# Two-layer residual trunk: gated FFNs around an mLSTM and a Mamba mixer

A Trainium2 kernel in Tile, and a series of changes to it. Each change is traced through the code, then its result is given.

`trunk` carries 512 tokens through two layers, each an FFN, a mixer and a second FFN; the mixer is `Mlstm` in the first layer and `Mamba` in the second. Projection weights arrive by DMA on the sync queue, are split into high and low F32R parts, and feed TensorE three matmuls per product, while ScalarE and VectorE evacuate PSUM and do most of the elementwise work. Working tiles come from 52 single-buffer SBUF slots and PSUM tiles from four rotating `mm` buffers and four `aux` banks; `Slots` hands out the SBUF slots and the `aux` banks in code order. `weave` and `spread` interleave generators so that projections run between the steps of a mixer, and Tile derives all semaphores from the tile accesses.

## The inputs

The reference program's inputs, by name, type and shape:

~~~text
x: float32 [1, 512, 1024]
c: float32 [1, 1024]
ada_w: float32 [2, 1024, 9216]
ada_b: float32 [2, 9216]
norm_pre: float32 [2, 3, 1024]
norm_post: float32 [2, 3, 1024]
ffn_w1: float32 [2, 2, 1024, 2816]
ffn_w3: float32 [2, 2, 1024, 2816]
ffn_w2: float32 [2, 2, 2816, 1024]
ml_w_in: float32 [1, 1024, 3080]
ml_b_gate: float32 [1, 8]
ml_norm_w: float32 [1, 1024]
ml_w_out: float32 [1, 1024, 1024]
mb_w_in: float32 [1, 1024, 5152]
mb_conv_w: float32 [1, 4, 3072]
mb_conv_b: float32 [1, 3072]
mb_dt_bias: float32 [1, 32]
mb_A_log: float32 [1, 32]
mb_D: float32 [1, 32]
mb_norm_w: float32 [1, 2048]
mb_w_out: float32 [1, 2048, 1024]
~~~

## The kernel

This version passes the check below.

~~~python
from contextlib import ExitStack, nullcontext
from itertools import chain
import concourse.bass as bass
import concourse.tile as tile
from concourse import mybir
from concourse.masks import make_identity
from concourse._compat import with_exitstack
F32 = mybir.dt.float32
F32R = mybir.dt.float32r
BF16 = mybir.dt.bfloat16
AF = mybir.ActivationFunctionType
ALU = mybir.AluOpType
P = 128
T = 512
D = 1024
ND = D // P
FF = 2816
NF = FF // P
NSUB = 3
DEPTH = 2
EPS = 1e-6
FULL = (0, T)
HA = (0, T // 2)
HB = (T // 2, T)
NT = T // P
LOG1P = [1.0, -0.49999892711639404, 0.33329710364341736, -0.24951615929603577,
         0.1966327428817749, -0.1526966691017151, 0.10543623566627502,
         -0.05637361481785774, 0.019542528316378593, -0.0031760570127516985]
W2_TAIL = 5
F_STAG = 4
KQ_STAG = 5
WOUT_0 = 3
WOUT_M = 6
START_W = (0,1,3)
START_ACT = 1
START_N = 1
START_C = (1,1,1,1,1,1,1,1)
N_SLOTS = 52
ADA_END = 20
ADA_R = (2,3,3,2)
@with_exitstack
def trunk(ctx: ExitStack, tc: tile.TileContext, i: dict, out: bass.AP):
    nc = tc.nc
    pool = lambda name, bufs=1, **k: ctx.enter_context(tc.tile_pool(name=name, bufs=bufs, **k))
    const = pool("const")
    xp = pool("xp")
    hmp = pool("hmp", 16)
    ygp = pool("ygp", 4)
    slp = pool("slp")
    rawp = pool("rawp", 4)
    whp = pool("whp", 3)
    wlp = pool("wlp", 3)
    accp = pool("accp", 1)
    smallp = pool("smallp", 4)
    mm = pool("mm", 4, space=bass.MemoryType.PSUM)
    aux = pool("aux", space=bass.MemoryType.PSUM)
    act = nc.scalar.activation
    tt = nc.vector.tensor_tensor
    ts = nc.vector.tensor_scalar
    stt = nc.vector.scalar_tensor_tensor
    matmul = nc.tensor.matmul
    class Slots:
        def __init__(self, pl, tag, n):
            self.pl, self.tag = pl, tag
            self.free_, self.used = list(range(n)), {}
        def get(self, dt, name, cols=T):
            k = self.free_.pop(0)
            t = self.pl.tile([P, cols], dt, tag=f"{self.tag}{k}", name=name)
            self.used[id(t)] = (k, t)
            return t
        def free(self, *tiles):
            for t in tiles:
                self.free_.append(self.used.pop(id(t))[0])
    slots, banks = Slots(slp, "s", N_SLOTS), Slots(aux, "a", 4)
    def slot(dt=F32, name="sl", cols=T):
        return slots.get(dt, name, cols)
    free = slots.free
    def ps_mm():
        return mm.tile([P, T], F32, tag="mm", name="mm")
    def ps_aux():
        return banks.get(F32, "aux")
    done_ps = banks.free
    def load_const(name):
        ap = i[name]
        t = const.tile(list(ap.shape), F32, name="c_" + name)
        nc.sync.dma_start(t, ap)
        return t
    c_in = load_const("c")
    x = []
    for t in range(NT):
        x.append(xp.tile([P, D], F32, name=f"x{t}"))
    ada_b = load_const("ada_b")
    n_pre = load_const("norm_pre")
    eps_t = const.tile([P, 1], F32, name="eps_t")
    nc.vector.memset(eps_t, EPS)
    ones = const.tile([P, P], F32, name="ones")
    nc.vector.memset(ones, 1.0)
    ident = const.tile([P, P], F32, name="ident")
    make_identity(nc, ident)
    ones_b = const.tile([P, 1], BF16, name="ones_b")
    nc.vector.memset(ones_b, 1.0)
    ones_r = const.tile([P, P], F32R, name="ones_r")
    nc.gpsimd.tensor_copy(ones_r, ones)
    mask = const.tile([P, T], F32, name="mask")
    nc.gpsimd.memset(mask, 1.0)
    mask_v = mask.rearrange("p (c t) -> p c t", t=P)
    nc.gpsimd.affine_select(out=mask_v, in_=mask_v, compare_op=ALU.is_ge, fill=0.0, base=0,
                            pattern=[[0, 4], [1, P]], channel_multiplier=-1)
    sel_f = const.tile([64, 32], F32, name="sel_f")
    nc.gpsimd.tensor_tensor(sel_f, ident[0:64, 0:32], ident[0:64, 32:64], ALU.add)
    sel = const.tile([64, 32], F32R, name="sel")
    nc.gpsimd.tensor_copy(sel, sel_f)
    csil = const.tile([P, ND], F32, name="csil")
    act(csil, c_in, AF.Silu)
    def unit(src, n=1024, hold=False, soon=True):
        raw = rawp.tile([P, 1024], F32, tag="raw", name="raw")
        nc.sync.dma_start(raw[:, :n], src)
        if hold:
            step = T
            his = [slot(F32R, "wh") for _ in range(-(-n // T))]
            los = [slot(F32R, "wl") for _ in range(-(-n // T))]
        else:
            step = 1024
            his = [whp.tile([P, 1024], F32R, tag="wh", name="wh")]
            los = [wlp.tile([P, 1024], F32R, tag="wl", name="wl")]
        with tc.high_priority() if soon else nullcontext():
            for q, (hi, lo) in enumerate(zip(his, los)):
                a, b = q * step, min(q * step + step, n)
                act(hi[:, :b - a], raw[:, a:b], AF.Copy)
                tt(lo[:, :b - a], raw[:, a:b], hi[:, :b - a].bitcast(F32), ALU.subtract)
        def part(a, w):
            q = a // step
            c = slice(a - q * step, a - q * step + w)
            return his[q][:, c], los[q][:, c]
        part.tiles = his + los if hold else []
        return part
    def mm3(ps, stat, mov, first, last):
        matmul(ps, stat[0], mov[0], start=first, stop=False)
        matmul(ps, stat[0], mov[1], start=False, stop=False)
        matmul(ps, stat[1], mov[0], start=False, stop=last)
    def split(dst_h, dst_l, src):
        act(dst_h, src, AF.Copy)
        tt(dst_l, src, dst_h.bitcast(F32), ALU.subtract)
    A, SH, G = {}, {}, {}
    adaq, ready = [], []
    def ada_kind(l, s, kind):
        st = {}
        def step(kc):
            raw = rawp.tile([P, 1024], F32, tag="raw", name="raw")
            nc.sync.dma_start(raw, i["ada_w"][l * 9 + s * 3 + kind - 2, kc])
            if kc == 0:
                st["acc"] = accp.tile([P, 1024], F32, tag="acc", name="acc")
                ts(st["acc"], raw, csil[:, 0:1], None, ALU.mult)
            else:
                stt(st["acc"], raw, csil[:, kc:kc + 1], st["acc"], ALU.mult, ALU.add)
            if kc == ND - 1:
                acc = st["acc"]
                if kind == 2:
                    parts = []
                    for c in range(2):
                        parts.append((slot(F32R, "adah"), slot(F32R, "adal")))
                        split(*parts[c], acc[:, c * T:(c + 1) * T])
                    ready.append(lambda: gate_rows(parts))
                else:
                    parts = [slot(BF16, "adas", 1024) for _ in range(3)]
                    act(parts[0], acc, AF.Copy)
                    tt(acc, acc, parts[0], ALU.subtract)
                    act(parts[1], acc, AF.Copy)
                    tt(parts[2], acc, parts[1], ALU.subtract)
                    ready.append(lambda: columns(parts))
        def columns(parts):
            ps = ps_aux()
            for j in range(ND):
                for q in range(3):
                    matmul(ps[:, j:j + 1], parts[q][:, j * P:(j + 1) * P], ones_b, start=q == 0, stop=q == 2)
            n0 = (l * 3 + s) * ND
            c0 = kind * DEPTH * NSUB * ND + n0
            r = const.tile([P, ND], F32, name=f"mod{l}{s}{kind}")
            tt(r, ps[:, :ND], ada_b[:, c0:c0 + ND], ALU.add)
            free(*parts)
            done_ps(ps)
            if kind == 0:
                SH[l, s] = r
            else:
                stt(r, r, 1.0, n_pre[:, n0:n0 + ND], ALU.add, ALU.mult)
                A[l, s] = r
        def gate_rows(parts):
            G[l, s] = []
            for c in range(2):
                rows = []
                for name in ("gate_b", "norm_post"):
                    rows.append(slot(name="row"))
                    nc.sync.dma_start(rows[-1], i[name][l * 3 + s:l * 3 + s + 1, c * T:(c + 1) * T].to_broadcast([P, T]))
                ps = ps_aux()
                for q, t in enumerate(parts[c]):
                    matmul(ps, ones_r, t, start=q == 0, stop=q == 1)
                g = slot(name="grow")
                tt(g, ps, rows[0], ALU.add)
                stt(g, g, 0.5 if s != 1 else 1.0, rows[1], ALU.mult, ALU.mult)
                G[l, s].append(g)
                free(*rows, *parts[c])
                done_ps(ps)
        for kc in range(ND):
            adaq.append(lambda kc=kc: step(kc))
    def settle():
        while ready:
            ready.pop(0)()
    def pump(n):
        settle()
        for _ in range(min(n, len(adaq))):
            adaq.pop(0)()
    for l in range(DEPTH):
        for s in range(NSUB):
            for kind in (1, 0, 2)[0 if l or s else 2:]:
                ada_kind(l, s, kind)
    def newton(out, r0, v):
        tt(v, v, r0, ALU.mult)
        tt(v, v, r0, ALU.mult)
        stt(out, v, 1.5, r0, ALU.add, ALU.mult)
    def rstat(src, scale):
        ps = ps_aux()
        matmul(ps, ones, src, start=True, stop=True)
        v = slot(name="v")
        act(src, ps, AF.Abs_reciprocal_sqrt, scale=scale, bias=eps_t)
        ts(v, ps, -0.5 * scale, -0.5 * EPS, ALU.mult, ALU.add)
        done_ps(ps)
        newton(src, src, v)
        free(v)
        return src
    def rcol(ss, more=None):
        st = smallp.tile([P, 4], F32, tag="rc", name="rc")
        r0, v, w, r = (st[:, q:q + 1] for q in range(4))
        if more is not None:
            ts(r, ss, more, 1.0 / D, ALU.add, ALU.mult)
        else:
            ts(r, ss, 1.0 / D, None, ALU.mult)
        act(r0, r, AF.Abs_reciprocal_sqrt, bias=eps_t)
        ts(v, r, EPS, -0.5, ALU.add, ALU.mult)
        ts(w, v, r0, r0, ALU.mult, ALU.mult)
        ts(r, w, 1.5, r0, ALU.add, ALU.mult)
        return r
    def sq_add(ss, src):
        if ss is None:
            ss = slot(name="ss")
            act(ss, src, AF.Square)
            return ss
        q = slot(name="sq")
        act(q, src, AF.Square)
        tt(ss, ss, q, ALU.add)
        free(q)
        return ss
    class Pre:
        def __init__(self, l, s):
            self.l, self.s = l, s
            self.hm = [[hmp.tile([P, T], F32R, tag="hm", name="hm") for _ in range(ND)] for _ in range(2)]
            self.pt = None
        def tok(self, t, scr):
            st = smallp.tile([P, 2], F32, tag="st", name="st")
            act(scr, x[t], AF.Square, accum_out=st[:, 0:1])
            r = rcol(st[:, 0:1])
            ts(scr, x[t], r, None, ALU.mult)
            if t % 2 == 0:
                self.pt = [ps_aux() for _ in range(ND // 2)]
            for d in range(ND):
                o = (d % 2) * 256 + (t % 2) * P
                nc.tensor.transpose(self.pt[d // 2][:, o:o + P], scr[:, d * P:(d + 1) * P], ident)
            if t % 2:
                self.half(HB if t == 3 else HA)
        def half(self, sl):
            a, b = sl
            for d in range(ND):
                src = self.pt[d // 2][:, (d % 2) * 256:(d % 2) * 256 + 256]
                A_, S_ = A[self.l, self.s][:, d:d + 1], SH[self.l, self.s][:, d:d + 1]
                v = slot(name="hv")
                ts(v[:, :256], src, A_, S_, ALU.mult, ALU.add)
                act(self.hm[0][d][:, a:b], src, AF.Identity, scale=A_, bias=S_)
                tt(self.hm[1][d][:, a:b], v[:, :256], self.hm[0][d][:, a:b].bitcast(F32), ALU.subtract)
                free(v)
            done_ps(*self.pt)
    raw0 = {}
    def load_first(kind, d, w):
        raw0[kind, d] = [slot(name="a0") for _ in range(2 * w)]
        for q, t in enumerate(raw0[kind, d]):
            o = d * D + q * T
            nc.sync.dma_start(t, i["ada_0"][kind, :, o:o + T])
    def ada_first(d, w):
        raws = [raw0.pop((kind, d)) for kind in (1, 0)]
        acc = slot(name="acc0")
        blk = lambda t, kc: t[:, kc * P:(kc + 1) * P]
        run = mod0[:, P * (1 + d % 2):P * (2 + d % 2)]
        ts(run, blk(raws[0][0], 0), csil[:, 0:1], None, ALU.mult)
        for kc in range(1, ND):
            stt(acc[:, :P] if kc == ND - 1 else run, blk(raws[0][kc // 4], kc % 4), csil[:, kc:kc + 1], run,
                ALU.mult, ALU.add)
        matmul(mod0[:, d:d + 1], acc[:, :P], ones[:, 0:1], start=True, stop=True)
        for q in range(2):
            v = raws[1][q].rearrange("p (k e) -> p k e", e=P)
            nc.gpsimd.tensor_tensor(v, v, csil[:, 4 * q:4 * q + 4].unsqueeze(2).to_broadcast([P, 4, P]), ALU.mult)
        t = raws[1][0]
        nc.gpsimd.tensor_tensor(t, t, raws[1][1], ALU.add)
        n = 4
        while n > START_N:
            n //= 2
            nc.gpsimd.tensor_tensor(t[:, :n * P], t[:, :n * P], t[:, n * P:2 * n * P], ALU.add)
        for k in range(n):
            matmul(mod0[:, ND + d:ND + d + 1], blk(t, k), ones[:, 0:1], start=k == 0, stop=k == n - 1)
        free(acc, *raws[0], *raws[1])
        cs = slice(d, d + w)
        a, b = A[0, 0][:, cs], SH[0, 0][:, cs]
        if w == 1:
            ts(a, mod0[:, cs], ab1[:, cs], n_pre[:, cs], ALU.add, ALU.mult)
        else:
            tt(a, mod0[:, cs], ab1[:, cs], ALU.add)
            tt(a, a, n_pre[:, cs], ALU.mult)
        tt(b, mod0[:, ND + d:ND + d + w], ada_b[:, cs], ALU.add)
    def new_yg():
        return [ygp.tile([P, D], F32, tag="yg", name="yg") for _ in range(NT)]
    class Start(Pre):
        def __init__(self):
            Pre.__init__(self, 0, 0)
        def tok(self, t, scr):
            st = smallp.tile([P, 2], F32, tag="st", name="st")
            act(scr, x[t], AF.Square, accum_out=st[:, 0:1])
            r = rcol(st[:, 0:1])
            ts(scr, x[t], r, None, ALU.mult)
        def chunk(self, d, w, xn):
            for kind in (1, 0):
                load_first(kind, d, w)
            pss = []
            for e in range(d, d + w):
                ps = ps_aux()
                for t in range(NT):
                    nc.tensor.transpose(ps[:, t * P:(t + 1) * P], xn[t][:, e * P:(e + 1) * P], ident)
                pss.append(ps)
                if len(pss) == 1:
                    ada_first(d, w)
                A_, S_ = A[0, 0][:, e:e + 1], SH[0, 0][:, e:e + 1]
                v = slot(name="hv")
                act(self.hm[0][e], ps, AF.Identity, scale=A_, bias=S_)
                if START_ACT:
                    act(v, ps, AF.Identity, scale=A_, bias=S_)
                else:
                    ts(v, ps, A_, S_, ALU.mult, ALU.add)
                tt(self.hm[1][e], v, self.hm[0][e].bitcast(F32), ALU.subtract)
                free(v)
                done_ps(ps)
    class Post:
        def __init__(self, l, s, nxt=None, yg=None):
            settle()
            self.yg = yg or new_yg()
            self.nxt = nxt
            self.pre = None
            self.ssq = smallp.tile([P, 2 * NT], F32, tag="ssq", name="ssq")
            self.grow = G[l, s]
        def evac(self, t, c, src):
            q = slot(name="sq")
            cs = slice(c * T, (c + 1) * T)
            act(q, src, AF.Square, accum_out=self.ssq[:, 2 * t + c:2 * t + c + 1])
            tt(self.yg[t][:, cs], src, self.grow[c], ALU.mult)
            free(q)
        def finish(self, t):
            r = rcol(self.ssq[:, 2 * t:2 * t + 1], self.ssq[:, 2 * t + 1:2 * t + 2])
            stt(x[t], self.yg[t], r, x[t], ALU.mult, ALU.add)
            if t == NT - 1:
                free(*self.grow)
            if self.nxt is None:
                nc.sync.dma_start(out[t], x[t])
                return
            if self.pre is None:
                self.pre = Pre(*self.nxt)
            self.pre.tok(t, self.yg[t])
    def proj(ps, wt, hm, sl, m=P):
        a, b = sl
        for k in range(ND):
            mm3(ps[:m, a:b], wt(k * m, m), (hm[0][k][:, a:b], hm[1][k][:, a:b]), k == 0, k == ND - 1)
    def out_main(y, units, acts, first, last):
        n = len(units)
        for u, src in enumerate(units):
            wt = unit(src)
            for e in range(2):
                ah, al = acts[2 * u + e]
                for t in range(NT):
                    c = slice(t * P, (t + 1) * P)
                    mm3(y[t], (ah[:, c], al[:, c]), wt(e * T, T), first and u == 0 and e == 0,
                        last and u == n - 1 and e == 1)
    def out_tail(ys, groups, first, done):
        held = [[unit(src, hold=True) for src in units] for units, _ in groups]
        for t in range(NT):
            c = slice(t * P, (t + 1) * P)
            for q, ((units, acts), wts) in enumerate(zip(groups, held)):
                p = ys[q][t]()
                n = len(acts)
                for k, (ah, al) in enumerate(acts):
                    mm3(p, (ah[:, c], al[:, c]), wts[k // 2]((k % 2) * T, T), first and k == 0, k == n - 1)
                    if t == NT - 1:
                        if k % 2:
                            free(*wts[k // 2].tiles)
                        if q == len(groups) - 1:
                            free(ah, al)
                done(t, p)
    def out_proj(units, acts, tail, post):
        n = len(acts) // 2
        y = [ps_aux() for _ in range(NT)]
        out_main(y, [units[0, u] for u in range(n)], acts, True, True)
        for t in range(NT):
            post.evac(t, 0, y[t])
            done_ps(y[t])
        y = [ps_mm() for _ in range(NT)]
        m = n - tail
        out_main(y, [units[1, u] for u in range(m)], acts[:2 * m], True, False)
        for a in acts[:2 * m]:
            free(*a)
        def done(t, p):
            post.evac(t, 1, p)
            post.finish(t)
        out_tail([[lambda t=t: y[t] for t in range(NT)]],
                 [([units[1, u] for u in range(m, n)], acts[2 * m:])], m == 0, done)
    class Ffn:
        def __init__(self, l, h):
            self.l, self.h, self.s = l, h, 2 * h
            self.g, self.w = {}, {}
        def weights(self, f, hold=False):
            self.w[f] = [unit(i["w13"][self.l, self.h, f, q], hold=hold, soon=not hold) for q in range(2)]
        def tile_in(self, f, sl, hm, p=None):
            a, b = sl
            if f not in self.w:
                self.weights(f)
            p = p or [ps_mm(), ps_mm()]
            for q in range(2):
                proj(p[q], self.w[f][q], hm, sl)
            if f not in self.g:
                self.g[f] = (slot(F32R, "gh"), slot(F32R, "gl"))
            gh, gl = self.g[f]
            s = slot(name="s")
            act(s[:, a:b], p[0][:, a:b], AF.Silu)
            tt(s[:, a:b], s[:, a:b], p[1][:, a:b], ALU.mult)
            split(gh[:, a:b], gl[:, a:b], s[:, a:b])
            free(s)
            if b == T:
                for w in self.w[f]:
                    free(*w.tiles)
        def first(self, hm):
            for f in range(F_STAG):
                self.weights(f, f > 0)
            for f in range(F_STAG):
                self.tile_in(f, HA, hm)
            for f in range(F_STAG):
                self.tile_in(f, HB, hm)
        def rest(self, hm, start, rate):
            for f in range(start, NF):
                self.tile_in(f, FULL, hm)
                if f < ADA_END:
                    pump(rate)
        def outp(self, post):
            out_proj(i["w2"][self.l, self.h], [self.g[f] for f in range(NF)], W2_TAIL, post)
    def softplus_tail(x, bias, n):
        te, ta = slot(name="e"), slot(name="lacc")
        e, acc = te[:n], ta[:n]
        act(e, x, AF.Abs, bias=bias)
        act(e, e, AF.Exp, scale=-1.0)
        ts(acc, e, LOG1P[-1], None, ALU.mult)
        for c in LOG1P[-2::-1]:
            stt(acc, acc, c, e, ALU.add, ALU.mult)
        free(te)
        return ta
    def split_rows(src):
        t = slot(F32R, "rows")
        act(t[0:32], src, AF.Copy)
        tt(t[32:64], src, t[0:32].bitcast(F32), ALU.subtract)
        return t
    def pick(h):
        return sel[:, h:h + 1].to_broadcast([64, P])
    class Mlstm:
        def __init__(self):
            self.k, self.q, self.og, self.w, self.h, self.vt = {}, {}, {}, {}, {}, {}
            self.hs = [None] * ND
        def gates(self, sl, hm):
            a, b = sl
            if a == 0:
                self.ig, self.fg = slot(name="ig"), slot(name="fg")
                self.w["g"] = unit(i["ml_wg"], ND * 64)
            ps = ps_mm()
            proj(ps, self.w["g"], hm, sl, 64)
            act(self.ig[0:32, a:b], ps[0:32, a:b], AF.Identity, bias=ml_bi)
            act(self.fg[0:32, a:b], ps[32:64, a:b], AF.Copy)
        def kq(self, j, sl, hm, hold=False):
            a, b = sl
            dst = self.k if j < 4 else self.q
            if j % 4 not in dst:
                dst[j % 4] = slot(name="kq")
                self.w[j] = unit(i["ml_wkq"][j], hold=hold, soon=not hold)
            ps = ps_mm()
            proj(ps, self.w[j], hm, sl)
            act(dst[j % 4][:, a:b], ps[:, a:b], AF.Copy, scale=P ** -0.5 if j < 4 else 1.0)
            if b == T:
                free(*self.w[j].tiles)
        def first(self, hm):
            order = (0, 4, 1, 5, 2, 6, 3, 7)
            for sl in (HA, HB):
                self.gates(sl, hm)
                for n in range(KQ_STAG):
                    self.kq(order[n], sl, hm, n > 0)
            for j in order[KQ_STAG:]:
                self.kq(j, FULL, hm)
        def rows(self):
            ig, fg = self.ig[0:32], self.fg[0:32]
            acc = softplus_tail(fg, ml_bf, 32)
            ts(fg, fg, ml_bf, 0.0, ALU.add, ALU.min)
            tt(fg, fg, acc[0:32], ALU.subtract)
            tb = slot(name="b")
            b, row_ones = tb[0:32], acc[0:32]
            nc.gpsimd.memset(row_ones, 1.0)
            nc.vector.tensor_tensor_scan(b, row_ones, fg, 0.0, ALU.mult, ALU.add)
            free(acc)
            tt(ig, ig, b, ALU.subtract)
            m = fg
            nc.vector.tensor_tensor_scan(m, ig, ig, 0.0, ALU.max, ALU.max)
            ts(m, m, -1.0, None, ALU.mult)
            tt(b, m, b, ALU.subtract)
            self.nM = split_rows(m)
            self.nm = split_rows(b)
            ps = ps_aux()
            for c in range(4):
                nc.tensor.transpose(ps[:, c * 32:(c + 1) * 32], ig[:, c * P:(c + 1) * P], ident[0:32, 0:32])
            self.naT = const.tile([P, P], F32, name="ml_naT")
            ts(self.naT, ps[:, :P], -1.0, None, ALU.mult)
            done_ps(ps)
            free(self.ig, self.fg, tb)
        def v(self, h, hm):
            ws = [unit(i["ml_wv"][h, u]) for u in range(2)]
            self.vt[h] = []
            for u in range(2):
                ps = ps_mm()
                for w in range(2):
                    t0 = (2 * u + w) * P
                    for k in range(ND):
                        mm3(ps[:, w * 256:(w + 1) * 256],
                            (hm[0][k][:, t0:t0 + P], hm[1][k][:, t0:t0 + P]),
                            ws[k // 4]((k % 4) * 256, 256), k == 0, k == ND - 1)
                self.vt[h].append(slot(name="v"))
                act(self.vt[h][u], ps, AF.Copy)
                yield
        def head(self, h):
            k, q, vt = self.k[h], self.q[h], self.vt[h]
            pm = ps_aux()
            matmul(pm, pick(h), self.nM[0:64], start=True, stop=True)
            st = []
            for c in range(4):
                t = slot(name="st")
                act(t[:, c * P:], pm[:, c * P:], AF.Relu, scale=-1.0, bias=self.naT[:, c * 32 + h:c * 32 + h + 1])
                act(t[:, c * P:], t[:, c * P:], AF.Exp, scale=-1.0)
                nc.gpsimd.affine_select(out=t[:, c * P:(c + 1) * P], in_=t[:, c * P:(c + 1) * P], compare_op=ALU.is_ge,
                                        fill=0.0, base=0, pattern=[[1, P]], channel_multiplier=-1)
                st.append(t)
            done_ps(pm)
            yield
            for c in range(4):
                ps = ps_aux()
                matmul(ps[:, c * P:], k[:, c * P:(c + 1) * P], q[:, c * P:], start=True, stop=True)
                tt(st[c][:, c * P:], ps[:, c * P:], st[c][:, c * P:], ALU.mult)
                done_ps(ps)
            free(k, q)
            yield
            sums = slot(name="sums")
            act(sums[:, :P], st[0][:, :P], AF.Copy)
            tt(sums[:, P:], st[0][:, P:], st[1][:, P:], ALU.add)
            for c in (2, 3):
                tt(sums[:, c * P:], sums[:, c * P:], st[c][:, c * P:], ALU.add)
            den, num = ps_aux(), [ps_aux(), ps_aux()]
            for j in range(2):
                for c in range(4):
                    o = (c % 2) * 256 + j * P
                    matmul(num[j][:, c * P:], vt[c // 2][:, o:o + P], st[c][:, c * P:], start=c == 0, stop=c == 3)
            matmul(den, ones, sums, start=True, stop=True)
            free(sums)
            free(*st, *vt)
            pn = ps_aux()
            matmul(pn, pick(h), self.nm[0:64], start=True, stop=True)
            em = slot(name="em")
            act(em, pn, AF.Exp)
            done_ps(pn)
            stt(em, den, -1.0, em, ALU.mult, ALU.max)
            tt(em, den, em, ALU.max)
            nc.vector.reciprocal(em, em)
            yield
            ss = None
            hs = []
            for j in range(2):
                t = slot(name="h")
                tt(t, num[j], em, ALU.mult)
                ss = sq_add(ss, t)
                hs.append(t)
            done_ps(den, *num)
            r = rstat(ss, 1.0 / 256)
            for j in range(2):
                d = 2 * h + j
                stt(hs[j], hs[j], ml_nw[:, d:d + 1], r, ALU.mult, ALU.mult)
            free(em, r)
            self.h[h] = hs
        def gate(self, h):
            for j in range(2):
                d = 2 * h + j
                t = self.h[h][j]
                stt(t, self.og[d], 1.0, t, ALU.add, ALU.mult)
                self.hs[d] = (slot(F32R, "hh"), slot(F32R, "hl"))
                split(self.hs[d][0], self.hs[d][1], t)
                free(t, self.og[d])
        def o(self, d, hm):
            ps = ps_mm()
            proj(ps, unit(i["ml_wo"][d]), hm, FULL)
            self.og[d] = slot(name="og")
            act(self.og[d], ps, AF.Tanh, scale=0.5)
        def outp(self, post):
            out_proj(i["ml_wout"], self.hs, 4, post)
    class Mamba:
        def __init__(self):
            self.gz, self.w, self.bc, self.xs, self.y = {}, {}, {}, {}, {}
        def dt(self, sl, hm):
            a, b = sl
            if a == 0:
                self.dtr = slot(name="dtr")
                self.w["dt"] = unit(i["mb_wdt"], ND * 32)
            ps = ps_mm()
            proj(ps, self.w["dt"], hm, sl, 32)
            act(self.dtr[0:32, a:b], ps[0:32, a:b], AF.Copy)
        def rows(self):
            dt = self.dtr[0:32]
            acc = softplus_tail(dt, mb_dtb, 32)
            ts(dt, dt, mb_dtb, 0.0, ALU.add, ALU.max)
            tt(dt, dt, acc[0:32], ALU.add)
            row_mask = acc[0:32]
            nc.gpsimd.memset(row_mask, 1.0)
            nc.gpsimd.memset(row_mask[:, 0:T:P], 0.0)
            ta, tw = slot(name="a"), slot(name="ws")
            a, w = ta[0:32], tw[0:32]
            ts(w, dt, mb_A, None, ALU.mult)
            nc.vector.tensor_tensor_scan(a, row_mask, w, 0.0, ALU.mult, ALU.add)
            free(acc)
            self.ar = split_rows(a)
            al = const.tile([32, 4], F32, name="al")
            nc.vector.tensor_copy(al, a[:, P - 1:T:P])
            for c in range(4):
                act(w[:, c * P:(c + 1) * P], a[:, c * P:(c + 1) * P], AF.Exp, scale=-1.0, bias=al[:, c:c + 1])
            tt(w, w, dt, ALU.mult)
            el = const.tile([32, 4], F32, name="el")
            act(el, al, AF.Exp)
            ed = const.tile([32, P], F32, name="ed")
            for c in range(4):
                ts(ed[:, c * 32:(c + 1) * 32], ident[0:32, 0:32], el[:, c:c + 1], None, ALU.mult)
            ps = ps_aux()
            matmul(ps[:, :P], ones[0:32, :], ed, start=True, stop=True)
            for q, src in enumerate((a, dt, w)):
                for c in range(4):
                    nc.tensor.transpose(ps[:, (q + 1) * P + c * 32:(q + 1) * P + (c + 1) * 32],
                                        src[:, c * P:(c + 1) * P], ident[0:32, 0:32])
            self.cols = slot(name="cols")
            act(self.cols, ps, AF.Copy)
            done_ps(ps)
            free(self.dtr, ta, tw)
        def z(self, g, j, sl, hm, hold=False):
            a, b = sl
            if a == 0:
                self.gz[g, j] = slot(name="gz")
                self.w["z", g, j] = unit(i["mb_wz"][g * 4 + j], hold=hold, soon=not hold)
            ps = ps_mm()
            proj(ps, self.w["z", g, j], hm, sl)
            th = slot(name="th")
            act(th[:, a:b], ps[:, a:b], AF.Tanh, scale=0.5)
            stt(self.gz[g, j][:, a:b], th[:, a:b], 1.0, ps[:, a:b], ALU.add, ALU.mult)
            free(th)
            if b == T:
                free(*self.w["z", g, j].tiles)
        def conv(self, ch, hm, ps=None):
            if ps is None:
                ps = ps_mm()
                proj(ps, unit(i["mb_wx"][ch]), hm, FULL)
            w = lambda k: mb_cw[:, ch * 4 + k:ch * 4 + k + 1]
            t = slot(name="cv")
            act(t, ps, AF.Identity, scale=w(3), bias=mb_cb[:, ch:ch + 1])
            for k in (2, 1, 0):
                s = 3 - k
                stt(t[:, s:], ps[:, :T - s], w(k), t[:, s:], ALU.mult, ALU.add)
            th = slot(name="th")
            act(th, t, AF.Tanh)
            stt(t, th, 1.0, t, ALU.add, ALU.mult)
            free(th)
            return t
        def first(self, hm):
            self.ps = [None, None]
            for sl in (HA, HB):
                a, b = sl
                self.dt(sl, hm)
                for j in range(4):
                    self.z(0, j, sl, hm, j > 0)
                for q in range(2):
                    if a == 0:
                        self.w["bc", q] = unit(i["mb_wx"][16 + 4 * q], hold=True, soon=False)
                        self.ps[q] = ps_mm()
                    proj(self.ps[q], self.w["bc", q], hm, sl)
                    if a:
                        free(*self.w["bc", q].tiles)
            self.bc[0] = [self.conv(16 + 4 * q, hm, self.ps[q]) for q in range(2)]
        def bcx(self, g, hm):
            if g > 0:
                self.bc[g] = []
                for q in range(2):
                    self.bc[g].append(self.conv(16 + 4 * q + g, hm))
                    yield
            self.xs[g] = []
            for j in range(4):
                self.xs[g].append(self.conv(g * 4 + j, hm))
                yield
        def zs(self, g, hm):
            for j in range(4):
                self.z(g, j, FULL, hm)
                yield
        def ssm(self, g):
            (Bf, Cf), xs, cols = self.bc[g], self.xs[g], self.cols
            col = lambda q, c: cols[:, q * P + c * 32 + g * 8:q * P + c * 32 + g * 8 + 8]
            ps = ps_aux()
            for c in range(4):
                cs = slice(c * P, (c + 1) * P)
                matmul(ps[:, cs], Bf[:, cs], Cf[:, cs], start=True, stop=True)
            gs = slot(name="gs")
            tt(gs, ps, mask, ALU.mult)
            done_ps(ps)
            ps = ps_aux()
            for c in range(4):
                nc.tensor.transpose(ps[:, c * P:(c + 1) * P], Bf[:, c * P:(c + 1) * P], ident)
            bt = slot(name="bt")
            act(bt, ps, AF.Copy)
            done_ps(ps)
            free(Bf)
            yield
            v8 = lambda ap: ap.rearrange("p (h e) -> p h e", e=64)
            b8 = lambda ap: ap.unsqueeze(2).to_broadcast([P, 8, 64])
            xdt, state = [], [None]
            for c in range(4):
                ps = ps_aux()
                for j in range(4):
                    nc.tensor.transpose(ps[:, j * P:(j + 1) * P], xs[j][:, c * P:(c + 1) * P], ident)
                t = slot(name="xdt")
                tt(v8(t), v8(ps), b8(col(2, c)), ALU.mult)
                xdt.append(t)
                if c < 3:
                    w = slot(name="xw")
                    tt(v8(w), v8(ps), b8(col(3, c)), ALU.mult)
                    done_ps(ps)
                    ps = ps_aux()
                    matmul(ps, bt[:, c * P:(c + 1) * P], w, start=True, stop=True)
                    free(w)
                    t = slot(name="state")
                    if c == 0:
                        act(t, ps, AF.Copy)
                    else:
                        tt(v8(t), v8(state[c]), b8(col(0, c)), ALU.mult)
                        tt(t, t, ps, ALU.add)
                    state.append(t)
                done_ps(ps)
                yield
            free(bt)
            tp = slot(F32R, "pair")
            pair = tp[0:64]
            nc.vector.tensor_copy(pair.rearrange("p (h e) -> p h e", e=64),
                                  sel_f[:, g * 8:g * 8 + 8].unsqueeze(2).to_broadcast([64, 8, 64]))
            for j in range(4):
                yp = ps_aux()
                for e in range(2):
                    hh = 2 * j + e
                    h = g * 8 + hh
                    pa = ps_aux()
                    matmul(pa, pick(h), self.ar[0:64], start=True, stop=True)
                    w = slot(name="w")
                    for c in range(4):
                        act(w[:, c * P:(c + 1) * P], pa[:, c * P:(c + 1) * P], AF.Relu, scale=-1.0,
                            bias=cols[:, P + c * 32 + h:P + c * 32 + h + 1])
                    act(w, w, AF.Exp, scale=-1.0)
                    done_ps(pa)
                    tt(w, w, gs, ALU.mult)
                    for c in range(4):
                        matmul(yp[e * 64:(e + 1) * 64, c * P:(c + 1) * P], xdt[c][:, hh * 64:(hh + 1) * 64],
                               w[:, c * P:(c + 1) * P], start=True, stop=True)
                    free(w)
                    yield
                pa, yi = ps_aux(), ps_aux()
                matmul(pa[:, P:], pair[:, j * P:(j + 1) * P], self.ar[0:64, P:], start=True, stop=True)
                ea = slot(name="ea")
                act(ea[:, P:], pa[:, P:], AF.Exp)
                for c in range(1, 4):
                    matmul(yi[:, c * P:(c + 1) * P], state[c][:, j * P:(j + 1) * P], Cf[:, c * P:(c + 1) * P],
                           start=True, stop=True)
                tt(ea[:, P:], yi[:, P:], ea[:, P:], ALU.mult)
                y = xs[j]
                stt(y, y, mb_D[:, g * 4 + j:g * 4 + j + 1], yp, ALU.mult, ALU.add)
                tt(y[:, P:], y[:, P:], ea[:, P:], ALU.add)
                done_ps(pa, yi, yp)
                free(ea)
                yield
            free(gs, Cf, tp, *xdt, *state[1:])
        def gated(self, g):
            ss = None
            ys = self.xs[g]
            for j in range(4):
                tt(ys[j], ys[j], self.gz[g, j], ALU.mult)
                free(self.gz[g, j])
                ss = sq_add(ss, ys[j])
            r = rstat(ss, 1.0 / (4 * 512))
            self.y[g] = []
            for j in range(4):
                stt(ys[j], ys[j], mb_nw[:, g * 4 + j:g * 4 + j + 1], r, ALU.mult, ALU.mult)
                yh, yl = slot(F32R, "yh"), slot(F32R, "yl")
                split(yh, yl, ys[j])
                self.y[g].append((yh, yl))
                free(ys[j])
            free(r)
        def wout(self, *gs):
            for c in range(2):
                y = [ps_mm() for _ in range(NT)]
                for g in gs:
                    for u in range(2):
                        out_main(y, [i["mb_wout"][g, c, u]], self.y[g][2 * u:2 * u + 2], g == gs[0] and u == 0,
                                 g == gs[-1] and u == 1)
                        if c:
                            for a in self.y[g][2 * u:2 * u + 2]:
                                free(*a)
                        if g != gs[-1] or u == 0:
                            yield
                for t in range(NT):
                    dst = self.yacc[t][:, c * T:(c + 1) * T]
                    if gs[0] == 0:
                        act(dst, y[t], AF.Copy)
                    else:
                        tt(dst, dst, y[t], ALU.add)
                yield
        def outp(self, post):
            g = 3
            cnt = [0]
            def done(t, p):
                c = cnt[0] % 2
                cnt[0] += 1
                dst = self.yacc[t][:, c * T:(c + 1) * T]
                tt(dst, dst, p, ALU.add)
                post.evac(t, c, dst)
                if c:
                    post.finish(t)
            out_tail([[ps_mm] * NT] * 2,
                     [([i["mb_wout"][g, c, u] for u in range(2)], self.y[g]) for c in range(2)], True, done)
    def weave(main, *others):
        rest = chain(*others)
        for _ in main:
            next(rest, None)
        for _ in rest:
            pass
    def spread(main, n, rest, m):
        done = 0
        for k, _ in enumerate(main):
            while done * n < (k + 1) * m and done < m:
                next(rest, None)
                done += 1
    f00, f01, f10, f11 = (Ffn(l, h) for l in range(2) for h in range(2))
    ml, mb = Mlstm(), Mamba()
    p = Start()
    xn = new_yg()
    for t in range(NT):
        nc.sync.dma_start(x[t], i["x"][t])
        p.tok(t, xn[t])
    A[0, 0], SH[0, 0] = (const.tile([P, ND], F32, name=f"mod00{q}") for q in range(2))
    ab1 = const.tile([P, ND], F32, name="ab1")
    ts(ab1, ada_b[:, DEPTH * NSUB * ND:DEPTH * NSUB * ND + ND], 1.0, None, ALU.add)
    mod0, p2 = ps_aux(), [ps_aux(), ps_aux()]
    d = 0
    for n, w in enumerate(START_C):
        p.chunk(d, w, xn)
        d += w
        if n in START_W:
            f = START_W.index(n)
            f00.weights(f, f > 0)
    done_ps(mod0)
    for f in range(3):
        f00.tile_in(f, FULL, p.hm, p2 if f == 2 else None)
    done_ps(*p2)
    ml_bi = load_const("ml_bi")
    ml_bf = load_const("ml_bf")
    ml_nw = load_const("ml_nw")
    mb_dtb = load_const("mb_dtb")
    mb_A = load_const("mb_A")
    mb_cw = load_const("mb_cw")
    mb_cb = load_const("mb_cb")
    mb_D = load_const("mb_D")
    mb_nw = load_const("mb_nw")
    for t in (ml_nw, mb_cw, mb_cb, mb_nw):
        nc.gpsimd.tensor_scalar(t, t, 0.5, None, ALU.mult)
    act(mb_A, mb_A, AF.Exp)
    nc.gpsimd.tensor_scalar(mb_A, mb_A, -1.0, None, ALU.mult)
    f00.rest(p.hm, 3, ADA_R[0])
    post = Post(0, 0, (0, 1))
    f00.outp(post)
    hm = post.pre.hm
    ml.first(hm)
    ml.rows()
    for _ in ml.v(0, hm):
        pass
    def os(*ds):
        for d in ds:
            ml.o(d, hm)
            pump(2)
            yield
    weave(ml.head(0), ml.v(1, hm), os(0, 1))
    weave(ml.head(1), ml.v(2, hm), os(2, 3))
    weave(ml.head(2), ml.v(3, hm), os(4, 5))
    weave(ml.head(3), os(6, 7))
    for h in range(4):
        ml.gate(h)
    free(ml.nM, ml.nm)
    post = Post(0, 1, (0, 2))
    ml.outp(post)
    f01.first(post.pre.hm)
    f01.rest(post.pre.hm, F_STAG, ADA_R[1])
    post = Post(0, 2, (1, 0))
    f01.outp(post)
    f10.first(post.pre.hm)
    f10.rest(post.pre.hm, F_STAG, ADA_R[2])
    post = Post(1, 0, (1, 1))
    f10.outp(post)
    hm = post.pre.hm
    mb.first(hm)
    mb.rows()
    for _ in mb.bcx(0, hm):
        pass
    mb.yacc = new_yg()
    for g in range(3):
        others = [mb.zs(g, hm)] if g else []
        others += [mb.wout(0)] if g == WOUT_0 else []
        others.append(mb.bcx(g + 1, hm))
        weave(mb.ssm(g), *others)
        mb.gated(g)
    rest = chain(mb.zs(3, hm), mb.wout(*range(1 if WOUT_0 < 3 else 0, 3)))
    spread(mb.ssm(3), 17, rest, WOUT_M)
    mb.gated(3)
    for _ in rest:
        pass
    free(mb.ar, mb.cols)
    post = Post(1, 1, (1, 2), mb.yacc)
    mb.outp(post)
    f11.first(post.pre.hm)
    f11.rest(post.pre.hm, F_STAG, ADA_R[3])
    f11.outp(Post(1, 2))
def _layout(inputs):
    import numpy as np
    c = lambda a: np.ascontiguousarray(a)
    g = {k: np.asarray(v) for k, v in inputs.items()}
    def stat(w, m=P):
        k, n = w.shape[-2:]
        w = w.reshape(w.shape[:-2] + (k // P, P, n // m, m))
        x = w.ndim
        w = w.transpose(tuple(range(x - 4)) + (x - 2, x - 3, x - 4, x - 1))
        return c(w.reshape(w.shape[:-2] + (-1,)))
    def mov(w):
        k = w.shape[-2]
        w = w.reshape(w.shape[:-2] + (k // 256, 2, P, 2, T))
        x = w.ndim
        w = w.transpose(tuple(range(x - 5)) + (x - 2, x - 5, x - 3, x - 4, x - 1))
        return c(w.reshape(w.shape[:-2] + (-1,)))
    def cols(a):
        return c(a.reshape(-1, P).T)
    r = {}
    r["x"] = c(g["x"][0].reshape(NT, P, D))
    r["c"] = cols(g["c"][0])
    ada = g["ada_w"].reshape(DEPTH, ND, P, 9, D).transpose(0, 3, 1, 2, 4).reshape(DEPTH * 9, ND, P, D)
    r["ada_w"] = c(ada[2:])
    first = ada[:2].transpose(0, 2, 1, 3)
    cuts = [sum(START_C[:n]) * P for n in range(len(START_C) + 1)]
    r["ada_0"] = c(np.concatenate([first[..., a:b].reshape(2, P, -1) for a, b in zip(cuts, cuts[1:])], axis=2))
    b = g["ada_b"].reshape(DEPTH * NSUB, 3, D)
    r["ada_b"] = cols(b[:, :2].transpose(1, 0, 2))
    r["gate_b"] = c(b[:, 2])
    r["norm_pre"] = cols(g["norm_pre"])
    r["norm_post"] = c(g["norm_post"].reshape(DEPTH * NSUB, D))
    r["w13"] = c(np.stack([stat(g["ffn_w1"]), stat(g["ffn_w3"])], axis=3))
    r["w2"] = mov(g["ffn_w2"])
    w = g["ml_w_in"][0]
    gate = np.zeros((D, 64), np.float32)
    gate[:, 0:4] = w[:, 3072:3076]
    gate[:, 32:36] = w[:, 3076:3080]
    r["ml_wg"] = stat(gate, 64)[0]
    r["ml_wkq"] = stat(np.concatenate([w[:, 512:1024], w[:, 0:512]], axis=1))
    r["ml_wv"] = c(stat(w[:, 1024:2048], 256).reshape(4, P, 2, 1024).transpose(0, 2, 1, 3))
    r["ml_wo"] = stat(w[:, 2048:3072])
    b = np.zeros((32, 1), np.float32)
    b[0:4, 0] = g["ml_b_gate"][0, 0:4]
    r["ml_bi"] = b
    b = np.zeros((32, 1), np.float32)
    b[0:4, 0] = g["ml_b_gate"][0, 4:8]
    r["ml_bf"] = b
    r["ml_nw"] = cols(g["ml_norm_w"][0])
    r["ml_wout"] = mov(g["ml_w_out"][0])
    w = g["mb_w_in"][0]
    r["mb_wz"] = stat(w[:, 0:2048])
    r["mb_wx"] = stat(w[:, 2048:5120])
    r["mb_wdt"] = stat(w[:, 5120:5152], 32)[0]
    r["mb_cw"] = c(g["mb_conv_w"][0].reshape(4, 24, P).transpose(2, 1, 0).reshape(P, 96))
    r["mb_cb"] = cols(g["mb_conv_b"][0])
    r["mb_dtb"] = c(g["mb_dt_bias"][0].reshape(32, 1))
    r["mb_A"] = c(g["mb_A_log"][0].reshape(32, 1))
    r["mb_D"] = cols(np.repeat(g["mb_D"][0], 64))
    r["mb_nw"] = cols(g["mb_norm_w"][0])
    r["mb_wout"] = mov(g["mb_w_out"][0].reshape(4, 512, D))
    return r
def kernel(**inputs):
    import numpy as np
    import concourse.bacc as bacc
    from concourse.bass_utils import run_bass_kernel_spmd
    nc = bacc.Bacc("TRN2", target_bir_lowering=False, num_devices=1, dynamic_dma_scratch_size=1024)
    arrays, aps = {}, {}
    for name, a in _layout(inputs).items():
        arrays[f"in_{name}"] = a
        aps[name] = nc.dram_tensor(f"in_{name}", a.shape, mybir.dt.from_np(a.dtype), kind="ExternalInput").ap()
    out = nc.dram_tensor("out_x", (NT, P, D), F32, kind="ExternalOutput").ap()
    with tile.TileContext(nc) as tc:
        trunk(tc, aps, out)
    r = run_bass_kernel_spmd(nc, [arrays], core_ids=[0])
    return np.asarray(r.results[0]["out_x"]).reshape(1, T, D)
~~~

## The check

Each version is built for the chip and then run in the instruction-level simulator with its race detector on. The run must end, and the outputs must be finite and agree with the reference within bounds. A version can fail by a data race (a PSUM bank conflict among them), a semaphore race, a deadlock, NaN or inf, wrong values, a read of memory that it has not written, or a refusal by the build. The simulator fills memory that was never written with NaN and refuses most reads of bytes that still belong to an earlier tile. Tile gives a tile its slot at its first write; tiles of one tag take their slots in the order in which the code first writes them, while other ready work may be reordered; a deadlock over slots is found when the kernel is built.

## Change 1, to the kernel above

~~~diff
--- before.py
+++ after.py
@@ -561,18 +561,15 @@
                 done_ps(ps)
             free(k, q)
             yield
-            sums = slot(name="sums")
-            act(sums[:, :P], st[0][:, :P], AF.Copy)
-            tt(sums[:, P:], st[0][:, P:], st[1][:, P:], ALU.add)
-            for c in (2, 3):
-                tt(sums[:, c * P:], sums[:, c * P:], st[c][:, c * P:], ALU.add)
             den, num = ps_aux(), [ps_aux(), ps_aux()]
-            for j in range(2):
-                for c in range(4):
-                    o = (c % 2) * 256 + j * P
-                    matmul(num[j][:, c * P:], vt[c // 2][:, o:o + P], st[c][:, c * P:], start=c == 0, stop=c == 3)
-            matmul(den, ones, sums, start=True, stop=True)
-            free(sums)
+            for c in range(4):
+                for j in range(3):
+                    if j == 0:
+                        lhs, dst = ones, den
+                    else:
+                        o = (c % 2) * 256 + (j - 1) * P
+                        lhs, dst = vt[c // 2][:, o:o + P], num[j - 1]
+                    matmul(dst[:, c * P:], lhs, st[c][:, c * P:], start=c == 0, stop=c == 3)
             free(*st, *vt)
             pn = ps_aux()
             matmul(pn, pick(h), self.nm[0:64], start=True, stop=True)
~~~

In `head`, the `sums` tile is dropped and `den` is accumulated over the four `st` tiles, in matmuls interleaved with those into `num`. Two things are to be checked: whether the `start` flags of `den`, `num[0]` and `num[1]` leave one another's partial sums intact, and whether the shrinking ranges `c * P:` add into each column of `den` exactly the `st` values that `sums` held.

`den`, `num[0]` and `num[1]` are three separate `ps_aux()` tiles of 512 fp32 columns, which is 2 KiB per partition, one whole bank each. The Trainium skill's page "PSUM — Partial Sum Buffer" states that a matmul opening a group clears the written bits of its own 2 KiB bank and of no other. Each bank receives one `start=True`, at c = 0, over all 512 columns and 128 partitions; c = 1, 2 and 3 then add where those bits are set. Interleaving the three destinations therefore disturbs no partial sum.

The removed `sums` held st[0] in columns 0–127, st[0] + st[1] in 128–255, and further st[2] from 256 and st[3] from 384. The matmul for c writes `dst[:, c * P:]` from `st[c][:, c * P:]`, so column block b of `den` receives st[0] to st[b], each summed over partitions by `ones`. That is the same set of terms, in another order of addition. The unwritten columns of `st[c]` below `c * P` are never read. `pn` takes the fourth bank, so the banks suffice.

Verdict: it passes the check.

Result: the version passed the check.

## Change 2, on top of change 1

~~~diff
--- before.py
+++ after.py
@@ -19,6 +19,7 @@
 NSUB = 3
 DEPTH = 2
 EPS = 1e-6
+BIG = 1e30
 FULL = (0, T)
 HA = (0, T // 2)
 HB = (T // 2, T)
@@ -101,11 +102,16 @@
     nc.vector.memset(ones_b, 1.0)
     ones_r = const.tile([P, P], F32R, name="ones_r")
     nc.gpsimd.tensor_copy(ones_r, ones)
-    mask = const.tile([P, T], F32, name="mask")
-    nc.gpsimd.memset(mask, 1.0)
-    mask_v = mask.rearrange("p (c t) -> p c t", t=P)
-    nc.gpsimd.affine_select(out=mask_v, in_=mask_v, compare_op=ALU.is_ge, fill=0.0, base=0,
+    ident_r = const.tile([P, P], F32R, name="ident_r")
+    nc.gpsimd.tensor_copy(ident_r, ident)
+    mask_f = slot(name="mask_f")
+    nc.gpsimd.memset(mask_f, 0.0)
+    mask_v = mask_f.rearrange("p (c t) -> p c t", t=P)
+    nc.gpsimd.affine_select(out=mask_v, in_=mask_v, compare_op=ALU.is_ge, fill=-BIG, base=0,
                             pattern=[[0, 4], [1, P]], channel_multiplier=-1)
+    mask_r = const.tile([P, T], F32R, name="mask_r")
+    nc.gpsimd.tensor_copy(mask_r, mask_f)
+    free(mask_f)
     sel_f = const.tile([64, 32], F32, name="sel_f")
     nc.gpsimd.tensor_tensor(sel_f, ident[0:64, 0:32], ident[0:64, 32:64], ALU.add)
     sel = const.tile([64, 32], F32R, name="sel")
@@ -522,8 +528,8 @@
             ps = ps_aux()
             for c in range(4):
                 nc.tensor.transpose(ps[:, c * 32:(c + 1) * 32], ig[:, c * P:(c + 1) * P], ident[0:32, 0:32])
-            self.naT = const.tile([P, P], F32, name="ml_naT")
-            ts(self.naT, ps[:, :P], -1.0, None, ALU.mult)
+            self.aT = const.tile([P, P], F32, name="ml_aT")
+            nc.vector.tensor_copy(self.aT, ps[:, :P])
             done_ps(ps)
             free(self.ig, self.fg, tb)
         def v(self, h, hm):
@@ -542,17 +548,19 @@
                 yield
         def head(self, h):
             k, q, vt = self.k[h], self.q[h], self.vt[h]
-            pm = ps_aux()
+            pm, pd = ps_aux(), ps_aux()
             matmul(pm, pick(h), self.nM[0:64], start=True, stop=True)
+            matmul(pd, pick(h), self.nM[0:64], start=True, stop=False)
+            matmul(pd, ident_r, mask_r, start=False, stop=True)
             st = []
             for c in range(4):
                 t = slot(name="st")
-                act(t[:, c * P:], pm[:, c * P:], AF.Relu, scale=-1.0, bias=self.naT[:, c * 32 + h:c * 32 + h + 1])
-                act(t[:, c * P:], t[:, c * P:], AF.Exp, scale=-1.0)
-                nc.gpsimd.affine_select(out=t[:, c * P:(c + 1) * P], in_=t[:, c * P:(c + 1) * P], compare_op=ALU.is_ge,
-                                        fill=0.0, base=0, pattern=[[1, P]], channel_multiplier=-1)
+                bias = self.aT[:, c * 32 + h:c * 32 + h + 1]
+                act(t[:, c * P:(c + 1) * P], pd[:, c * P:(c + 1) * P], AF.Exp, bias=bias)
+                if c < 3:
+                    act(t[:, (c + 1) * P:], pm[:, (c + 1) * P:], AF.Exp, bias=bias)
                 st.append(t)
-            done_ps(pm)
+            done_ps(pm, pd)
             yield
             for c in range(4):
                 ps = ps_aux()
@@ -651,7 +659,9 @@
                     nc.tensor.transpose(ps[:, (q + 1) * P + c * 32:(q + 1) * P + (c + 1) * 32],
                                         src[:, c * P:(c + 1) * P], ident[0:32, 0:32])
             self.cols = slot(name="cols")
-            act(self.cols, ps, AF.Copy)
+            act(self.cols[:, 0:P], ps[:, 0:P], AF.Copy)
+            act(self.cols[:, P:2 * P], ps[:, P:2 * P], AF.Copy, scale=-1.0)
+            act(self.cols[:, 2 * P:], ps[:, 2 * P:], AF.Copy)
             done_ps(ps)
             free(self.dtr, ta, tw)
         def z(self, g, j, sl, hm, hold=False):
@@ -719,7 +729,7 @@
                 cs = slice(c * P, (c + 1) * P)
                 matmul(ps[:, cs], Bf[:, cs], Cf[:, cs], start=True, stop=True)
             gs = slot(name="gs")
-            tt(gs, ps, mask, ALU.mult)
+            act(gs, ps, AF.Copy)
             done_ps(ps)
             ps = ps_aux()
             for c in range(4):
@@ -766,12 +776,12 @@
                     hh = 2 * j + e
                     h = g * 8 + hh
                     pa = ps_aux()
-                    matmul(pa, pick(h), self.ar[0:64], start=True, stop=True)
+                    matmul(pa, pick(h), self.ar[0:64], start=True, stop=False)
+                    matmul(pa, ident_r, mask_r, start=False, stop=True)
                     w = slot(name="w")
                     for c in range(4):
-                        act(w[:, c * P:(c + 1) * P], pa[:, c * P:(c + 1) * P], AF.Relu, scale=-1.0,
+                        act(w[:, c * P:(c + 1) * P], pa[:, c * P:(c + 1) * P], AF.Exp,
                             bias=cols[:, P + c * 32 + h:P + c * 32 + h + 1])
-                    act(w, w, AF.Exp, scale=-1.0)
                     done_ps(pa)
                     tt(w, w, gs, ALU.mult)
                     for c in range(4):
~~~

Masking moves into PSUM by a matmul adding `mask_r`, the `AF.Relu` clamps go, and `self.aT` and the middle block of `self.cols` change sign. Two things are to be checked: whether every rewritten `AF.Exp` argument is non-positive up to rounding where kept and hugely negative where masked, in `head` and `ssm`, and whether the four `aux` banks suffice with `pd` held beside `pm`.

In `head`, `nM` carries -M_t, the negated running maximum that starts at 0, and `self.aT` carries a_s, the `ig` value entering that maximum. The sum a_s - M_t is at most 0 for s ≤ t, up to the rounding of the F32R parts. The diagonal block of `st[c]` reads `pd`, where `ident_r` times `mask_r` adds 0 for t ≥ p and -1e30 otherwise; Exp of the latter is 0. Later columns, `(c + 1) * P:`, hold only t > s and read `pm`, so all of `c * P:` is written. In `ssm`, `pa` holds a_t plus the same mask and the bias is now -a_s. Since `a` falls along a chunk, a_t - a_s is at most 0 where kept, and masked `w` is 0, so the unmasked but finite `gs` is harmless.

`pd` and `pa` are each opened by `start=True` over the full bank, and the mask matmul adds onto it. At the start of `head` all four banks are free; `pm` and `pd` take two and return both before the first `yield`. The later peak, `den`, two `num` and `pn`, is four, and `pn` is back before the woven `pump` can ask for one.

Verdict: it passes the check.

Result: the version passed the check.

## Change 3, on top of change 1

~~~diff
--- before.py
+++ after.py
@@ -651,7 +651,9 @@
                     nc.tensor.transpose(ps[:, (q + 1) * P + c * 32:(q + 1) * P + (c + 1) * 32],
                                         src[:, c * P:(c + 1) * P], ident[0:32, 0:32])
             self.cols = slot(name="cols")
-            act(self.cols, ps, AF.Copy)
+            act(self.cols[:, 0:P], ps[:, 0:P], AF.Copy)
+            act(self.cols[:, P:2 * P], ps[:, P:2 * P], AF.Copy, scale=-1.0)
+            act(self.cols[:, 2 * P:], ps[:, 2 * P:], AF.Copy)
             done_ps(ps)
             free(self.dtr, ta, tw)
         def z(self, g, j, sl, hm, hold=False):
~~~

In `Mamba.rows`, `self.cols` is filled by three ScalarE copies of `ps` rather than one, and columns `P:2 * P` are scaled by -1.0. Two things are to be checked: whether `ssm`, which computes `w` with `AF.Relu` at `scale=-1.0`, takes its bias from `self.cols` with the sign it needs, and whether the column ranges negated and not negated match the blocks written into `ps`.

`ssm` forms `w` in two steps: `AF.Relu` of `pa` with `scale=-1.0` and a bias from `cols[:, P + c * 32 + h:...]`, then `AF.Exp` with `scale=-1.0`. `pa` is `pick(h)` times `self.ar`, that is a_t in every partition, so the value exponentiated is -Relu(bias - a_t). Within a chunk `a` accumulates non-positive steps `dt * mb_A`, hence a_s ≥ a_t for s ≤ t, and a bias of +a_s yields exp(a_t - a_s). The bias stored here is -a_s. Then bias - a_t equals |a_s| + |a_t|, Relu keeps it, and `w` is exp(a_t + a_s): too small by the factor exp(2a_s) for every kept pair.

The blocks of `ps` are the `ed` matmul in 0–127, then the transposes of `a` in 128–255, of `dt` in 256–383 and of `w` in 384–511. The negated range covers exactly `a`, and the ranges `0:P` and `2 * P:` carry the others unchanged, so no block is cut or left unwritten. The sign alone decides: `yp` accumulates under-weighted intra-chunk terms, `gated` and the projections pass them on, and `out` holds finite but wrong values.

Verdict: it gives wrong values.

Result: the version gave wrong values.

~~~text
output 0 (1, 512, 1024): relative error 6.848e-02 (under 2e-2 is asked for); farthest at (0, 369, 396): -0.5854825973510742 for -1.968180775642395
~~~
